# A change to a kernel

A Trainium2 kernel in Tile. Each change is traced through the code before it is run; then its result is given, and at the end why.

## The inputs

From the reference program:

~~~python
D_MODEL = 1024
BATCH = 1
SEQ = 256
DEPTH = 1
GRID_W = 64
CTX_LEN = 256
N_DIR = 2
CONV_K = 5
CHUNK = 64
EPS = 1e-6
FFN_RES = 0.5
D_FF = 2816
GDN_HEADS = 8
GDN_DK = 128
GDN_DV = 128
GDN_QK = GDN_HEADS * GDN_DK
GDN_V = GDN_HEADS * GDN_DV
MB_INNER = 2 * D_MODEL
MB_HEADDIM = 64
MB_HEADS = MB_INNER // MB_HEADDIM
MB_GROUPS = 2
MB_HPG = MB_HEADS // MB_GROUPS
MB_STATE = 128
MB_XBC = MB_INNER + 2 * MB_GROUPS * MB_STATE
IN_SIZES = (2 * GDN_QK + GDN_V, GDN_V, N_DIR * GDN_HEADS, N_DIR * GDN_HEADS, MB_INNER, MB_XBC, N_DIR * MB_HEADS, 2 * D_MODEL)
D_IN = 2 * GDN_QK + 2 * GDN_V + 2 * N_DIR * GDN_HEADS + MB_INNER + MB_XBC + N_DIR * MB_HEADS + 2 * D_MODEL
kernel_name = "hybrid_gdn_ssd_macaron_prefix"
_first_inputs = setup_inputs
_narrow_inputs = setup_inputs
~~~

The reference program's inputs, by name, type and shape:

~~~text
x: float32 [1, 256, 1024]
c: float32 [1, 1024]
ctx: float32 [1, 256, 1024]
c_ctx: float32 [1024]
w_ada: float32 [1, 1024, 9216]
b_ada: float32 [1, 9216]
norm_g: float32 [1, 3, 1024]
ffn_w_gu: float32 [1, 2, 1024, 5632]
ffn_w_down: float32 [1, 2, 2816, 1024]
w_in: float32 [1, 1024, 10848]
gdn_conv_w: float32 [1, 5, 3072]
gdn_A_log: float32 [1, 2, 8]
gdn_dt_bias: float32 [1, 2, 8]
gdn_norm_g: float32 [1, 128]
mb_conv_w: float32 [1, 5, 2560]
mb_conv_b: float32 [1, 2560]
mb_A_log: float32 [1, 2, 32]
mb_dt_bias: float32 [1, 2, 32]
mb_D: float32 [1, 32]
mb_norm_g: float32 [1, 2048]
w_branch_gdn: float32 [1, 1024, 1024]
w_branch_mb: float32 [1, 2048, 1024]
w_out: float32 [1, 1024, 1024]
final_g: float32 [1024]
~~~

## The kernel

This version passes the check below. Parts that the changes do not touch are left out, as marked.

~~~python
from contextlib import ExitStack
import concourse.bass as bass
import concourse.tile as tile
from concourse import mybir
F32 = mybir.dt.float32
F32R = mybir.dt.float32r
AF = mybir.ActivationFunctionType
ALU = mybir.AluOpType
AX = mybir.AxisListType
PSUM = bass.MemoryType.PSUM
DRAM = bass.MemoryType.DRAM
P = 128
D = 1024
KD = 8
NL = 256
NT = 512
FF = 2816
MF = 22
# ... lines 19 to 31 stand in the diff
    nc = tc.nc
# ... lines 33 to 41 stand in the diff
class Packed:
    def __init__(self, t):
        self.t = t
    def __getitem__(self, k):
        j = k // 2
        return self.t[j // 2 * 2][:, k % 2, NL * (j % 2):NL * (j % 2) + NL]
class Ring:
    def __init__(self, kern, nslots, name, tag="s4"):
        if tag == "s4":
            t = [kern.s4([P, 2, 512], f"{name}{i}") for i in range(nslots)]
        else:
            t = [kern.tp.tile([P, 2, 512], F32, tag=tag, bufs=nslots, name=f"{name}{i}") for i in range(nslots)]
        self.b = [x[:, j] for x in t for j in range(2)]
        self.i = 0
    def __call__(self, shape=None):
        a = self.b[self.i % len(self.b)]
        self.i += 1
        if shape is None:
            return a
        if len(shape) == 2:
            return a[:, 0:shape[1]]
        return a[:, 0:shape[1] * shape[2]].rearrange("p (a b) -> p a b", a=shape[1])
class Kernel:
    def __init__(self, tc, ctx, I, out, dbg):
        self.tc, self.nc, self.I, self.out = tc, tc.nc, I, out
        self.dbg = dbg or (lambda name, ap: None)
        pool = lambda name, bufs=1, **kw: ctx.enter_context(tc.tile_pool(name=name, bufs=bufs, **kw))
        self.cp = pool("const")
        self.wp = pool("wts")
        self.sp = pool("data")
        self.tp = pool("tmp")
        self.pm = pool("psm", space=PSUM)
        self.ps = pool("pss", space=PSUM)
        self.dp = pool("scr", space=DRAM)
        self.wprio = 2000000
    def const(self, shape, name, dt=F32):
        return self.cp.tile(shape, dt, name=name)
    def load_const(self, name, shape, bcast=False):
        t = self.const(shape, name)
        src = self.I[name]
        self.nc.scalar.dma_start(t, src.to_broadcast(shape) if bcast else src)
# ... lines 83 to 88 stand in the diff
        return self.tp.tile(shape, dt, tag="t4", bufs=T4, name=name)
    def t2(self, shape, name, dt=F32, tag="tA"):
        return self.tp.tile(shape, dt, tag=tag, bufs=TAGS[tag], name=name)
    def mmp(self, shape=(P, 512), name="acc"):
        return self.pm.tile(list(shape), F32, tag="mm", bufs=BANKS["mm"], name=name)
    def smp(self, shape=(P, 512), name="psx", tag="tr"):
        return self.ps.tile(list(shape), F32, tag=tag, bufs=BANKS[tag], name=name)
    def unit(self, src, eng="dve"):
        nc = self.nc
        n = src.shape[-1]
        keep, self.tc.cur_priority = self.tc.cur_priority, self.wprio
        raw = self.raw([P, n], "raw")
        nc.sync.dma_start(raw, src)
        hi = self.wp.tile([P, n], F32R, tag="whi", bufs=NHI, name="whi")
        nc.scalar.copy(hi, raw)
        lo = self.wp.tile([P, n], F32R, tag="wlo", bufs=NLO, name="wlo")
        eng = nc.gpsimd if eng == "pool" else nc.vector
        eng.tensor_tensor(lo, raw, hi.bitcast(F32), op=ALU.subtract)
# ... lines 107 to 109 left out
    def raw(self, shape, name):
        return self.wp.tile(shape, F32, tag="raw", bufs=NRAW, name=name)
    def mm3(self, acc, wh, wl, xh, xl, start, stop):
        mm = self.nc.tensor.matmul
        mm(acc, wh, xh, start=start, stop=False)
        mm(acc, wh, xl, start=False, stop=False)
        mm(acc, wl, xh, start=False, stop=stop)
    def run(self):
        self.prio(1)
        self.setup()
        self.ada_first()
        hH, hL = self.norm_h(0, NT)
        bg = self.ada_rest()
        self.ffn(0, hH, hL, NT, bg)
        hH, hL = self.norm_h(1, NT)
        self.mixer(hH, hL)
        hH, hL = self.norm_h(2, NL)
        self.ffn(1, hH, hL, NL, None)
        self.final()
# ... lines 129 to 135 stand in the diff
        nc.scalar.dma_start(cT, I["cT"])
        self.cTs = self.const([P, KD, 2], "cTs")
        nc.scalar.activation(self.cTs, cT, AF.Silu)
        for i in range(2):
            nc.scalar.activation(self.cs[i], self.cs[i], AF.Silu)
        self.junk = self.t4([P, D], "junk")
# ... lines 142 to 155 left out
        self.ident = tri("ident", ALU.is_equal, 1)
# ... lines 157 to 159 left out
    def ada_col(self, w, s, t):
        self.nc.vector.tensor_tensor_reduce(
            out=self.junk, in0=w, in1=self.cs[s], scale=1.0, scalar=0.0,
            op0=ALU.mult, op1=ALU.add, accum_out=self.ada[s][:, t:t + 1])
    def ada_first(self):
        nc = self.nc
        pa = self.smp([P, len(ADA_PE), 2], "pada", "ch")
        iv = 0
        vt = [m for m in range(16) if m not in ADA_PE]
# ... lines 169 to 211 left out
        self.nc.gpsimd.tensor_tensor(out, out, mh.to_broadcast(list(out.shape)), op=ALU.pow)
    def rstd_rows(self, n, name):
# ... lines 214 to 216 left out
        for k in range(KD):
            sq = self.t2([P, n], "sq")
# ... lines 219 to 229 left out
    def norm_h(self, i, n):
# ... lines 231 to 243 left out
        hH = Ks(self, KD, n, f"hH{i}")
        hL = Ks(self, KD, n, f"hL{i}")
        if i == 0:
            xn = Ks(self, KD, n, "xn", F32)
# ... lines 248 to 250 left out
        for k in range(KD):
            t = self.t2([P, n], "ht")
            for (s, a, b), g in zip(streams, sc):
                sh = self.ada[s][:, 24 * i + k:24 * i + k + 1]
                if i == 0:
                    nc.scalar.activation(hH[k][:, a:b], xn[k][:, a:b], AF.Identity, bias=sh, scale=g[:, k:k + 1])
                    nc.vector.tensor_scalar(out=t[:, a:b], in0=xn[k][:, a:b], scalar1=g[:, k:k + 1], scalar2=sh,
                                            op0=ALU.mult, op1=ALU.add)
                    (nc.vector if k % 2 else nc.gpsimd).tensor_tensor(hL[k][:, a:b], t[:, a:b], hH[k].bitcast(F32)[:, a:b], op=ALU.subtract)
                else:
# ... lines 261 to 263 left out
                    nc.vector.scalar_tensor_tensor(out=hL[k][:, a:b], in0=t[:, a:b], scalar=sh,
                                                   in1=hH[k].bitcast(F32)[:, a:b], op0=ALU.add, op1=ALU.subtract)
        return hH, hL
    def ffn(self, i, hH, hL, n, bg):
        nc, I = self.nc, self.I
        wgu, wdn = I[f"wgu{i}"], I[f"wdn{i}"]
        streams = [(0, 0, NL)] + ([(1, NL, NT)] if n == NT else [])
        gcol = 16 if i == 0 else 64
# ... lines 272 to 278 stand in the diff
                    wh, wl = self.unit(wgu[2 * (m0 + m) + gu])
                    a = self.mmp([P, n])
                    for k in range(KD):
                        sl = slice(k * P, k * P + P)
                        self.mm3(a, wh[:, sl], wl[:, sl], hH[k], hL[k], k == 0, k == KD - 1)
                    acc.append(a)
                sg = self.t2([P, n], "sg")
                nc.scalar.activation(sg, acc[0], AF.Silu)
                ac = self.t2([P, n], "ac")
                nc.vector.tensor_tensor(ac, sg, acc[1], op=ALU.mult)
                h, l = aH[m], aL[m]
                nc.vector.tensor_copy(h, ac)
                nc.vector.tensor_tensor(l, ac, h.bitcast(F32), op=ALU.subtract)
                for _ in range(3):
                    if bg is not None:
                        next(bg, None)
            if m0 == 0:
                for s, a, b in streams:
# ... lines 297 to 299 left out
                    hg.append(g)
            cur = None
            for t in range(8 * ch):
                m, k = divmod(t, ch)
# ... lines 304 to 329 left out
        acc = self.mmp([P, n])
# ... lines 331 to 334 left out
    def conv_silu(self, acc, n, cw, outt=None, bias=None):
        nc = self.nc
        R = n // 64
        buf = self.cbuf[self.ncb % len(self.cbuf)]
        self.ncb += 1
        a3 = acc.rearrange("p (r c) -> p r c", c=64)
        nc.scalar.copy(buf[:, 0:R, 2:66], a3)
        if R == 8:
            nc.scalar.copy(buf[:, 5:8, 0:2], a3[:, 4:7, 62:64])
            nc.scalar.copy(buf[:, 4:7, 66:68], a3[:, 5:8, 0:2])
        u = self.cv([P, n])
        u3 = u.rearrange("p (r c) -> p r c", c=64)
        nc.scalar.activation(u, acc, AF.Identity, scale=cw[:, 2:3], bias=0.0 if bias is None else bias)
        for j in (0, 1, 3, 4):
            nc.vector.scalar_tensor_tensor(out=u3, in0=buf[:, 0:R, j:j + 64], scalar=cw[:, j:j + 1], in1=u3,
                                           op0=ALU.mult, op1=ALU.add)
        th = self.cv([P, n])
        nc.scalar.activation(th, u, AF.Tanh)
        outt = th if outt is None else outt
        nc.vector.scalar_tensor_tensor(out=outt, in0=th, scalar=1.0, in1=u, op0=ALU.add, op1=ALU.mult)
        return outt
    def mixer(self, hH, hL):
        nc, I = self.nc, self.I
# ... lines 358 to 361 left out
        self.prio(10)
        self.mix_setup()
        self.abdt()
        self.cv = Ring(self, 3, "cv")
        take = lambda g, n=1: [next(g, None) for _ in range(n)]
        z, k = self.z_gen(), self.keys()
        for i in range(8):
            take(k)
            if i % 2:
                take(z)
        take(k)
        self.prio(12)
        self.elim()
        self.prio(20)
        v = self.values()
# ... lines 377 to 395 stand in the diff
    def mix_setup(self):
        nc, V = self.nc, self.nc.vector
        self.ncb = 0
        self.cbuf = [self.const([P, 8, 68], f"cbuf{i}") for i in range(2)]
# ... lines 400 to 402 left out
        self.cwm = self.load_const("cwm", [P, 20, 5])
        self.cbias = self.load_const("cbm", [P, 20])
        for t in (self.cwg, self.cwm, self.cbias):
# ... lines 406 to 409 left out
        self.gng = self.load_const("gng", [P, 1])
        V.tensor_scalar(out=self.gng, in0=self.gng, scalar1=0.5, scalar2=None, op0=ALU.mult)
        dt = lambda shape, name: self.dp.tile(shape, F32, name=name)
        self.gsd = dt([8, 8, P], "gsd")
# ... lines 414 to 419 stand in the diff
        self.zAsc = dt([8, P, NL], "zAsc")
        self.zsc = dt([2, 4, P, 512], "zsc")
        self.Lsd = dt([8, 8, P, P], "Lsd")
        self.Tsd = dt([P, 2, 32, 32], "Tsd")
    def abdt(self):
        nc, V, I = self.nc, self.nc.vector, self.I
        hH, hL = self.hH, self.hL
        C = self.const
        raw = self.raw([P, KD, 96], "rawabd")
        nc.sync.dma_start(raw, I["wabd"])
        wh = self.wp.tile([P, KD, 96], F32R, tag="whi", bufs=NHI, name="whabd")
        nc.scalar.copy(wh, raw)
        wl = self.wp.tile([P, KD, 96], F32R, tag="wlo", bufs=NLO, name="wlabd")
        V.tensor_tensor(wl, raw, wh.bitcast(F32), op=ALU.subtract)
        pab = self.smp([P, 4, 96], "pab", "ch")
        mm = nc.tensor.matmul
        for t in range(4):
            sl = slice(t * P, t * P + P)
            for k in range(KD):
                mm(pab[:, t], hH[k][:, sl], wh[:, k], start=k == 0, stop=False)
                mm(pab[:, t], hL[k][:, sl], wh[:, k], start=False, stop=False)
                mm(pab[:, t], hH[k][:, sl], wl[:, k], start=False, stop=k == KD - 1)
        xa = self.t2([P, 4, 96], "xa", tag="tM")
        ab = self.t2([P, 96], "abias", tag="tS")
        nc.scalar.dma_start(ab, I["abias"].to_broadcast([P, 96]))
        V.tensor_tensor(xa, pab, ab.rearrange("p (o c) -> p o c", o=1).to_broadcast([P, 4, 96]), op=ALU.add)
        bt = self.bt = C([P, 4, 16], "bt")
        nc.scalar.activation(bt, xa[:, :, 16:32], AF.Exp, scale=-1.0)
        V.tensor_scalar(out=bt, in0=bt, scalar1=1.0, scalar2=None, op0=ALU.add)
        V.reciprocal(bt, bt)
        nbt = self.nbt = C([P, 4, 16], "nbt")
        V.tensor_scalar(out=nbt, in0=bt, scalar1=-1.0, scalar2=None, op0=ALU.mult)
        sp = C([P, 4, 96], "spl")
        e = self.t2([P, 4, 96], "spe", tag="tS")
        z2 = self.t2([P, 4, 96], "spz", tag="tS")
        V.tensor_scalar(out=e, in0=xa, scalar1=-1.0, scalar2=None, op0=ALU.mult)
        V.tensor_tensor(e, e, xa, op=ALU.min)
        nc.scalar.activation(e, e, AF.Exp)
        V.tensor_scalar(out=sp, in0=e, scalar1=2.0, scalar2=None, op0=ALU.add)
        V.reciprocal(sp, sp)
        V.tensor_tensor(e, e, sp, op=ALU.mult)
        V.tensor_tensor(z2, e, e, op=ALU.mult)
        V.tensor_scalar(out=sp, in0=z2, scalar1=1.0 / 17, scalar2=None, op0=ALU.mult)
        for q in (15, 13, 11, 9, 7, 5, 3):
            V.scalar_tensor_tensor(out=sp, in0=sp, scalar=1.0 / q, in1=z2, op0=ALU.add, op1=ALU.mult)
        V.scalar_tensor_tensor(out=sp, in0=sp, scalar=1.0, in1=e, op0=ALU.add, op1=ALU.mult)
        V.tensor_scalar(out=xa, in0=xa, scalar1=0.0, scalar2=None, op0=ALU.max)
        V.scalar_tensor_tensor(out=sp, in0=sp, scalar=2.0, in1=xa, op0=ALU.mult, op1=ALU.add)
# ... lines 468 to 470 left out
        V.tensor_scalar(out=alog, in0=alog, scalar1=-1.0, scalar2=None, op0=ALU.mult)
# ... lines 472 to 482 left out
        V.tensor_scalar(out=ngc, in0=gc[:, :, 0:16], scalar1=-1.0, scalar2=None, op0=ALU.mult)
        pt = self.smp([P, 4, 80], "pto", "ch")
        mm(pt, self.ones, g, start=True, stop=True)
        gt = self.gt = C([P, 4, 80], "gt")
        V.tensor_copy(gt, pt)
        neg = self.neg = C([P, 4, 16], "neg")
        nc.scalar.activation(neg, gc[:, :, 0:16], AF.Exp)
        V.tensor_scalar(out=neg, in0=neg, scalar1=-1.0, scalar2=None, op0=ALU.mult)
        wk = self.wk = C([P, 4, 16], "wk")
# ... lines 492 to 494 left out
        egt = self.egt = C([P, 4, 16], "egt")
# ... lines 496 to 503 left out
        for d, tri in ((0, self.UT), (1, self.LT)):
            pr = self.smp([8, 4, P], "prow", "ch")
            for t in range(4):
                mm(pr[:, t], g[:, t, 8 * d:8 * d + 8], tri, start=True, stop=True)
            rw = self.t2([8, 4, P], f"rows_g{d}", tag="tL")
            nc.scalar.copy(rw, pr)
            nc.scalar.dma_start(self.gsd.rearrange("h (t d) p -> h t d p", d=2)[:, :, d], rw)
            pr = self.smp([32, 2, P], "prow", "ch")
            for t in range(2):
                mm(pr[:, t], g[:, t, 16 + 32 * d:48 + 32 * d], tri, start=True, stop=True)
            rw = self.t2([32, 2, P], f"rows_a{d}", tag="tL")
            nc.scalar.copy(rw, pr)
            nc.scalar.dma_start(self.asd.rearrange("t h p -> h t p")[32 * d:32 * d + 32], rw)
    def l2(self, src, n, dst, scale, eps):
        nc, V = self.nc, self.nc.vector
        nt = n // P
        pv = self.smp([P, nt, P], "l2t")
        for t in range(nt):
            nc.tensor.transpose(pv[:, t], src[:, t * P:t * P + P], self.ident)
        sq = self.t2([P, nt, P], "l2q")
        nc.scalar.activation(sq, pv, AF.Square)
        r = self.tp.tile([P, nt], F32, tag="l2r", bufs=2, name="l2r")
        V.tensor_reduce(out=r, in_=sq, op=ALU.add, axis=AX.X)
        self.rsqrt(r, r, scale, eps)
        tok = self.t2([P, nt, P], "l2n")
        V.tensor_tensor(tok, pv, r.rearrange("p (t o) -> p t o", o=1).to_broadcast([P, nt, P]), op=ALU.mult)
        pb = self.smp([P, n], "l2b")
        for t in range(nt):
            nc.tensor.transpose(pb[:, t * P:t * P + P], tok[:, t], self.ident)
        nc.scalar.copy(dst, pb)
# ... lines 534 to 540 stand in the diff
            nc.sync.dma_start(nb[hb * 64:hb * 64 + 64], self.bsd.rearrange("h t d p -> (h t d) p")[:, hb * 64:hb * 64 + 64])
# ... lines 542 to 548 stand in the diff
            for d in range(2):
                nc.gpsimd.affine_select(out=gr[:, :, d], in_=gr[:, :, d], pattern=[[0, 4], [-1, P]], base=0, channel_multiplier=1,
                                        compare_op=ALU.is_gt, fill=1e30 if d == 0 else -1e30)
                for t in range(4):
                    u = 8 * d + h
                    nc.scalar.activation(gr[:, t, d], gr[:, t, d], AF.Exp, scale=-1.0 if d == 0 else 1.0,
                                         bias=(self.gc if d == 0 else self.ngc)[:, t, u:u + 1])
# ... lines 556 to 562 stand in the diff
                for sb in range(2):
                    hs = slice(hb * 64 + sb * 32, hb * 64 + sb * 32 + 32)
                    nc.sync.dma_start(N[hb * 64 + 8 * h:hb * 64 + 8 * h + 8, sb], self.Lsd[h, :, hs, hs])
            yield
    def decay(self, t, d):
        nc = self.nc
        gr = self.c4([P, 8, P], "gr")
        src = self.gsd[:, 2 * t + d].rearrange("(o h) p -> o h p", o=1)
        nc.sync.dma_start(gr, src.to_broadcast([P, 8, P]))
        E = self.c4([P, 8, P], "E")
        s = -1 if d == 0 else 1
        nc.gpsimd.affine_select(out=E, in_=gr, pattern=[[0, 8], [-s, P]], base=0, channel_multiplier=s,
                                compare_op=ALU.is_ge, fill=-1e30)
        for h in range(8):
            u = 8 * d + h
            nc.scalar.activation(E[:, h], E[:, h], AF.Exp, bias=self.ngc[:, t, u:u + 1])
        return E, gr
    def c4(self, shape, name, dt=F32):
        return self.tp.tile(shape, dt, tag="c4", bufs=2, name=name)
    @staticmethod
    def bc(ap, n, w):
        return ap.rearrange("p (h o) -> p h o", o=1).to_broadcast([ap.shape[0], n, w])
    @staticmethod
# ... lines 586 to 592 stand in the diff
        for k in range(1, 31):
            nr = 31 - k
            tmp = self.t2([P, 2, nr, k], "etmp")
            V.tensor_tensor(tmp, N[:, :, k + 1:32, k:k + 1].to_broadcast([P, 2, nr, k]),
                            N[:, :, k:k + 1, 0:k].to_broadcast([P, 2, nr, k]), op=ALU.mult)
            o = N[:, :, k + 1:32, 0:k]
            V.tensor_tensor(o, o, tmp, op=ALU.add)
# ... lines 600 to 602 left out
    def tok_major(self, s, dst, name):
        nc = self.nc
        pv = self.smp([P, 4, P], "ptm")
        for t in range(4):
            nc.tensor.transpose(pv[:, t], s[:, t * P:t * P + P], self.ident)
        xt = self.t2([P, 4, P], name)
        nc.scalar.copy(xt, pv)
        nc.scalar.dma_start(dst, xt)
    def values(self):
        for h in range(8):
            acc = self.proj("wv", h, self.hH, self.hL, NT)
            s = self.conv_silu(acc, NT, self.cwg[:, 16 + h])
            self.tok_major(s, self.vsc[:, :, h].rearrange("t p c -> p t c"), "vt")
            yield
    def lat_h(self):
        nc = self.nc
        for i, X in enumerate((self.hH, self.hL)):
            for j in (0, 2):
                dst, src = X.t[j][:, :, NL:NT], X.t[j + 1].bitcast(F32)[:, :, 0:NL]
                if i:
                    nc.vector.tensor_copy(dst, src)
                else:
                    nc.scalar.copy(dst, src)
        self.hH, self.hL = Packed(self.hH.t), Packed(self.hL.t)
    def queries(self):
        qT = self.qT = Ks(self, 8, NL, "qT", F32)
        for h in range(8):
            acc = self.proj("wq", h, self.hH, self.hL, NL)
            s = self.conv_silu(acc, NL, self.cwg[:, h])
            self.l2(s, NL, qT[h], 128.0, 128.0 * EPS)
    def xs_part(self, m0, m1):
        for m in range(m0, m1):
# ... lines 635 to 645 stand in the diff
            self.conv_silu(acc, NT, self.cwm[:, 16 + gi], BT[:, gi], self.cbias[:, 16 + gi:17 + gi])
            pv = self.smp([P, 2, P], "pB")
# ... lines 648 to 657 stand in the diff
            accs = [self.mmp([P, 512]) for _ in range(2)]
            for kk in range(4):
                wh, wl = self.unit(self.I["wzB"][4 * cb + kk], "pool")
                for j in range(2):
                    k = 2 * kk + j
                    wsl = slice(512 * j, 512 * j + 512)
                    for t in range(2):
                        sl = slice(t * P, t * P + P)
                        mm = nc.tensor.matmul
                        mm(accs[t], self.hH[k][:, sl], wh[:, wsl], start=k == 0, stop=False)
                        mm(accs[t], self.hH[k][:, sl], wl[:, wsl], start=False, stop=False)
                        mm(accs[t], self.hL[k][:, sl], wh[:, wsl], start=False, stop=k == 7)
            for t in range(2):
                th = self.t2([P, 512], "zbt", tag="tZ")
                nc.scalar.activation(th, accs[t], AF.Tanh, scale=0.5)
                V.scalar_tensor_tensor(out=th, in0=th, scalar=1.0, in1=accs[t], op0=ALU.add, op1=ALU.mult)
                nc.scalar.dma_start(self.zsc[t, cb], th)
            yield
        for m in range(8):
            acc = self.proj("wzA", m, self.hH, self.hL, NL)
            th = self.t2([P, NL], "zth", tag="tZ")
            nc.scalar.activation(th, acc, AF.Tanh, scale=0.5)
            V.scalar_tensor_tensor(out=th, in0=th, scalar=1.0, in1=acc, op0=ALU.add, op1=ALU.mult)
            nc.scalar.dma_start(self.zAsc[m], th)
            yield
        for m in range(16):
            acc = self.proj("wg", m, self.hH, self.hL, NL)
            th = self.t2([P, NL], "gth", tag="tZ")
            nc.scalar.activation(th, acc, AF.Tanh, scale=0.5)
            nc.scalar.dma_start(self.gsc[m], th)
            yield
    def merge(self, s):
        nc, V = self.nc, self.nc.vector
        tiles = (TF[s], TB[s])
# ... lines 692 to 698 stand in the diff
        for r in (0, 64):
            V.memset(TT[1][r:r + 32, :, r + 32:r + 64], 0.0)
            V.memset(TD[r:r + 32, :, 32:64], 0.0)
        Lm = self.tp.tile([P, 16, 96], F32, tag="lm", bufs=1, name="Lm")
        L21, L10 = Lm[:, :, 0:64], Lm[:, :, 64:96]
        q4 = [slice(32 * i, 32 * i + 32) for i in range(4)]
        c2 = [slice(0, 32), slice(32, 64)]
        part = lambda d, q: TD[q4[q], :, c2[q % 2]] if d == 0 else TT[1][q4[q], :, q4[q]]
        for d in range(2):
            t = tiles[d]
            nc.sync.dma_start(L21[hi, 8 * d:8 * d + 8], self.Lsd[:, 2 * t + d, 64:128, 0:64].rearrange("h r c -> r h c"))
            src = self.Tsd.rearrange("(b h j) s r c -> b j s r h c", b=2, h=8)
            for q in range(4):
                nc.sync.dma_start(part(d, q), src[q // 2, 2 * t + d, q % 2])
            for hb in range(2):
# ... lines 714 to 721 stand in the diff
                for h in range(8):
                    nc.tensor.matmul(px[q4[q], d, h], part(d, q)[:, h], self.ident[q4[q], q4[q]], start=True, stop=True)
                V.tensor_tensor(B1[q4[q], d], px[q4[q], d], bc(nbt[q4[q], tiles[d], 8 * d:8 * d + 8], 8, 32), op=ALU.mult)
        for q in (0, 2):
            for d in range(2):
                for h in range(8):
                    nc.tensor.matmul(pw[q4[q], d, h], L10[q4[q + 1], 8 * d + h], B1[q4[q + 1], d, h], start=True, stop=True)
            nc.scalar.copy(B1[q4[q]], pw[q4[q]])
        for q in (0, 2):
            for d in range(2):
                for h in range(8):
                    nc.tensor.matmul(pw[q4[q + 1], d, h], B1[q4[q], d, h], part(d, q)[:, h], start=True, stop=True)
# ... lines 734 to 845 stand in the diff
        yH = Ks(self, 8, NL, "yaH")
        yL = Ks(self, 8, NL, "yaL")
# ... lines 848 to 863 stand in the diff
            nc.sync.dma_start(zA, self.zAsc[2 * h2:2 * h2 + 2].rearrange("m p n -> p m n"))
            V.scalar_tensor_tensor(out=ya, in0=pv, scalar=self.gng, in1=zA, op0=ALU.mult, op1=ALU.mult)
            nc.scalar.copy(yH.t[j][:, hs], ya)
            nc.gpsimd.tensor_tensor(yL.t[j][:, hs], ya, yH.t[j].bitcast(F32)[:, hs], op=ALU.subtract)
        mg = self.mg = Ks(self, 8, NL, "mg", F32)
        for m in range(8):
            acc = self.proj("wbg", m, yH, yL, NL)
            ga = self.t2([P, NL], "ga", tag="tL")
            nc.sync.dma_start(ga, self.gsc[m])
            V.scalar_tensor_tensor(out=mg[m], in0=ga, scalar=1.0, in1=acc, op0=ALU.add, op1=ALU.mult)
    def ssd_pre(self):
        nc, V = self.nc, self.nc.vector
        gt, gc, dt = self.gt, self.gc, self.dt
        cbs = self.s4([P, 8, P], "cbm")
        cbt = self.s4([P, 8, P], "cbo")
        cbf = cbt.rearrange("p a b -> p (a b)")
        wc = self.wc = cbf[:, 512:640].rearrange("p (a b c) -> p a b c", a=2, b=2)
        for j in range(2):
            for d in range(2):
                t = 2 + j
                cs = slice(16 + 32 * d, 48 + 32 * d)
                w = wc[:, j, d]
                V.tensor_tensor(w, gt[:, t, cs], gc[:, t, cs], op=ALU.subtract)
                if d == j:
                    V.tensor_tensor(w, w, gt[:, 5 - t, cs], op=ALU.add)
        nc.scalar.activation(wc, wc, AF.Exp)
# ... lines 890 to 895 left out
        for d in range(2):
            cs = slice(16 + 32 * d, 48 + 32 * d)
# ... lines 898 to 905 left out
        BT, CT = self.BT, self.CT
        for gi in range(2):
            pcb = self.smp([P, 4, P], "pcb", "sd")
            for t in range(2):
                ts = slice(t * P, t * P + P)
# ... lines 911 to 916 left out
    def ssd_half(self, gi, hf):
        nc, V, G = self.nc, self.nc.vector, self.nc.gpsimd
        CT = self.CT
# ... lines 920 to 926 left out
        for d in range(2):
            pS = self.smp([P, 512], "pSs", "sd")
# ... lines 929 to 938 left out
        for d in range(2):
            for t in range(2):
# ... lines 941 to 943 left out
                E = self.t4([P, 8, P], "Es")
# ... lines 945 to 951 left out
                for j in range(8):
                    nc.tensor.matmul(py[:, j], E[:, j], xd[:, 64 * j:64 * j + 64], start=True, stop=True)
                V.tensor_tensor(v3(y[:, t]), v3(y[:, t]), py, op=ALU.add)
                yield
        for d in range(2):
            t0, t1 = (0, 1) if d == 0 else (1, 0)
            xo = self.t2([P, 512], "xo", tag="tS")
            G.tensor_tensor(v3(xo), v3(xl[:, t0]), b64(self.wl[:, d, hsl]), op=ALU.mult)
            Sm = self.t2([P, 512], "Sm", tag="tS")
            G.tensor_tensor(v3(Sm), v3(S0[:, d]), b64(self.egm[:, d, hsl]), op=ALU.mult)
            hs8 = slice(32 * d + hsl.start, 32 * d + hsl.stop)
            for t in (t0, t1):
                ts = slice(t * P, t * P + P)
                po = self.smp([P, 512], "pyo", "sd")
                if t == t0:
                    nc.tensor.matmul(po, CT[:, gi, ts], S0[:, d], start=True, stop=True)
                else:
                    nc.tensor.matmul(po, CT[:, gi, ts], Sm, start=True, stop=False)
                    nc.tensor.matmul(po, self.cbo[:, d, gi], xo, start=False, stop=True)
                tmp = self.t2([P, 512], "yo", tag="tS")
                V.tensor_tensor(v3(tmp), v3(po), b64(self.ecs[:, t, hs8]), op=ALU.mult)
                G.tensor_tensor(y[:, t], y[:, t], tmp, op=ALU.add)
            yield
        for t in range(2):
            zt = self.t2([P, 512], "zt", tag="tL")
            nc.sync.dma_start(zt, self.zsc[t, 2 * gi + hf])
            V.tensor_tensor(y[:, t], y[:, t], zt, op=ALU.mult)
# ... lines 979 to 985 stand in the diff
        r = self.const([P, 2], f"yr{gi}")
        V.tensor_tensor(r, self.rsum[:, :, gi, 0], self.rsum[:, :, gi, 1], op=ALU.add)
        self.rsqrt(r, r, 1.0 / 1024, 4 * EPS)
# ... lines 989 to 994 stand in the diff
            pv = self.smp([P, 2, NL], "pyb", "tr")
            for j in range(2):
                c = 2 * c2 + j
                for t in range(2):
                    nc.tensor.transpose(pv[:, j, t * P:t * P + P], y[c // 4][:, t, (c % 4) * P:(c % 4) * P + P], self.ident)
# ... lines 1000 to 1007 stand in the diff
        mg = self.mg
        mH = Ks(self, 8, NL, "mH")
        mL = Ks(self, 8, NL, "mL")
        for m in range(8):
            acc = self.mmp([P, NL])
            for u in range(2):
                wh, wl = self.unit(I["wbm"][2 * m + u])
                yH, yL = self.yb[u]
                for k in range(8):
                    sl = slice(k * P, k * P + P)
                    self.mm3(acc, wh[:, sl], wl[:, sl], yH[k], yL[k], u == 0 and k == 0, u == 1 and k == 7)
            gb = self.t2([P, NL], "gb", tag="tL")
            nc.sync.dma_start(gb, self.gsc[8 + m])
            V.scalar_tensor_tensor(out=gb, in0=gb, scalar=1.0, in1=acc, op0=ALU.add, op1=ALU.mult)
            V.tensor_tensor(gb, gb, mg[m], op=ALU.add)
            nc.scalar.copy(mH[m], gb)
            V.tensor_tensor(mL[m], gb, mH[m].bitcast(F32), op=ALU.subtract)
        self.x[0] = Ks(self, KD, NL, "xl", F32)
        gm = self.const([P, 8], "gmix")
        V.tensor_scalar(out=gm, in0=self.ada[0][:, 40:48], scalar1=0.5, scalar2=None, op0=ALU.mult)
        for m in range(8):
            acc = self.proj("wo", m, mH, mL, NL, "dve")
            xs = self.x[0][m]
            xo = self.t2([P, NL], "xo", tag="tL")
            nc.sync.dma_start(xo, self.xsd[:, m])
            V.scalar_tensor_tensor(out=xs, in0=acc, scalar=gm[:, m:m + 1], in1=xo, op0=ALU.mult, op1=ALU.add)
# ... lines 1034 to 1070 left out
    A["wk"], A["wv"], A["wq"], A["wzA"] = (_tiles(t, full(1024, 1024)) for t in (k, v, q, za))
# ... lines 1072 to 1089 left out
def kernel(**inputs):
# ... lines 1091 to 1095 left out
    I = {n: nc.dram_tensor("in_" + n, a.shape, mybir.dt.from_np(a.dtype), kind="ExternalInput").ap()
# ... lines 1097 to 1103 left out
~~~

## The check

Each version is built for the chip and then run in the instruction-level simulator with its race detector on. The run must end, and the outputs must be finite and agree with the reference within bounds. A version can fail by a data race, a semaphore race, a deadlock, NaN or inf, wrong values, a read of memory that it has not written, or a refusal by the build. The simulator fills memory that was never written with NaN and refuses most reads of bytes that still belong to an earlier tile. Tile gives a tile its slot at its first write; tiles of one tag take their slots in the order in which the code first writes them, while other ready work may be reordered; a deadlock over slots is found when the kernel is built. The race detector takes semaphore waits and drains, with what follows from them, as order. Queue order serves between TensorE's matmuls and transposes, except in the row-tile case below; on another engine it does not order a compute instruction's write after an earlier compute instruction's read, whatever the distance. It also counts as data races, when nothing orders them, two engines on one PSUM bank and 32-partition quadrant, reads included; two matmuls from different row tiles of one tiling mode into one bank and quadrant; and two Pool instructions in which different Q7 cores both read or both write the same 16 partitions, the cores being counted from each operand's start partition. Most reads of SBUF or PSUM bytes last written under another tensor's name are refused, padding included.

## Change 1, to the kernel above

~~~diff
--- before.py
+++ after.py
@@ -19,13 +19,13 @@
 EPS = 1e-6
 TF = (2, 3, 0, 1)
 TB = (3, 2, 1, 0)
-S4 = 18
-BANKS = dict(mm=3, tr=2, ch=2, sd=1)
+S4 = 16
+BANKS = dict(mm=3, tr=1, ch=2, sd=1, mg=1)
 NRAW, NHI, NLO = 3, 3, 3
 TAGS = dict(tA=4, tS=3, tL=2, tM=2, tZ=2)
 T4 = 2
 TC_KW = dict(schedule_with_timeline_sim=True)
-CHUNKS = (6, 6, 6, 4)
+CHUNKS = (8, 8, 6)
 ADA_PE = [3, 6, 9, 12, 15]
 ADA_ORDER = list(range(16))
 def body(tc, I, out, dbg=None):
@@ -33,9 +33,10 @@
     with ExitStack() as ctx:
         Kernel(tc, ctx, I, out, dbg).run()
 class Ks:
-    def __init__(self, kern, nk, n, name, dt=F32R):
+    def __init__(self, kern, nk, n, name, dt=F32R, tag="s4"):
         w = min(nk, 1024 // n)
-        self.t = [kern.s4([P, w, n], name, dt) for _ in range(-(-nk // w))]
+        new = kern.s4 if tag == "s4" else kern.tt
+        self.t = [new([P, w, n], name, dt) for _ in range(-(-nk // w))]
         self.w = w
     def __getitem__(self, k):
         return self.t[k // self.w][:, k % self.w]
@@ -83,6 +84,10 @@
         return t
     def s4(self, shape, name, dt=F32):
         return self.sp.tile(shape, dt, tag="s4", bufs=S4, name=name)
+    def tt(self, shape, name, dt=F32):
+        return self.tp.tile(shape, dt, tag="tt", bufs=4, name=name)
+    def kt(self, shape, name):
+        return self.tp.tile(shape, F32, tag="kt", bufs=2, name=name)
     def prio(self, p):
         self.tc.cur_priority = 1000000 * p
     def t4(self, shape, name, dt=F32, bufs=3):
@@ -129,7 +134,7 @@
     def setup(self):
         nc, I = self.nc, self.I
         self.x = [Ks(self, KD, NL, "xl", F32), Ks(self, KD, NL, "xc", F32)]
-        self.cs = [self.tp.tile([P, D], F32, tag="tt", bufs=3, name="cs") for _ in range(2)]
+        self.cs = [self.kt([P, D], "cs") for _ in range(2)]
         for i in range(2):
             nc.sync.dma_start(self.cs[i], I["crow"][:, i].to_broadcast([P, D]))
         cT = self.const([P, KD, 2], "cT")
@@ -272,7 +277,7 @@
         hg = []
         m0 = 0
         for ch in CHUNKS:
-            aH, aL = Ks(self, ch, n, "aH"), Ks(self, ch, n, "aL")
+            aH, aL = Ks(self, ch, n, "aH"), Ks(self, ch, n, "aL", tag="tt")
             for m in range(ch):
                 acc = []
                 for gu in range(2):
@@ -377,19 +382,38 @@
         take(v, 2)
         take(z, 9)
         take(v, 7)
+        self.prio(13)
+        self.chain_start()
+        T0 = self.merge(0)
+        T1 = self.merge(1)
+        self.chain_step(0, T0)
+        T2 = self.merge(2)
+        self.chain_step(1, T1)
+        T3 = self.merge(3)
+        self.prio(22)
+        self.B_part()
+        self.xs_part(0, 16)
+        self.lat_h()
+        self.C_part()
         self.queries()
-        self.xs_part(0, 16)
-        self.BC_part()
+        self.prio(30)
+        take(z, 30)
+        self.chain_out()
         self.prio(13)
-        self.chain()
-        self.prio(30)
+        self.chain_step(2, T2)
+        self.chain_step(3, T3)
+        self.prio(15)
         self.ssd_pre()
+        self.y, self.yb = [], []
         for gi in range(2):
             for _ in self.ssd_group(gi):
-                take(z)
-        take(z, 30)
-        self.prio(60)
+                pass
+        self.prio(50)
+        self.ssd_out(0)
+        self.prio(51)
         self.gdn_out()
+        self.prio(52)
+        self.ssd_out(1)
         self.prio(70)
         self.mb_out()
         self.prio(80)
@@ -414,6 +438,7 @@
         self.bsd = dt([8, 4, 2, P], "bsd")
         self.asd = dt([2, 64, P], "asd")
         self.ksc = dt([4, P, 8, P], "ksc")
+        self.kTsc = dt([4, P, 8, P], "kTsc")
         self.vsc = dt([4, P, 8, P], "vsc")
         self.xsc = dt([4, P, 2048], "xsc")
         self.gsc = dt([16, P, NL], "gsc")
@@ -534,7 +559,6 @@
         return tok
     def keys(self):
         nc, V = self.nc, self.nc.vector
-        kT = self.kT = Ks(self, 8, NT, "kT", F32)
         N = self.N = self.n8([P, 2, 32, 32], "N")
         nb = self.nb = self.const([P, 64], "nb")
         for hb in range(2):
@@ -542,7 +566,9 @@
         for h in range(8):
             acc = self.proj("wk", h, self.hH, self.hL, NT)
             s = self.conv_silu(acc, NT, self.cwg[:, 8 + h])
-            tok = self.l2(s, NT, kT[h], 1.0, EPS)
+            kT = self.t2([P, NT], "kT", tag="tS")
+            tok = self.l2(s, NT, kT, 1.0, EPS)
+            nc.scalar.dma_start(self.kTsc[:, :, h].rearrange("t p c -> p t c"), kT.rearrange("p (t c) -> p t c", t=4))
             nc.scalar.dma_start(self.ksc[:, :, h].rearrange("t p c -> p t c"), tok)
             gr = self.c4([P, 4, 2, P], "gr")
             nc.sync.dma_start(gr.rearrange("p t d c -> p (t d) c"), self.gsd[h:h + 1].to_broadcast([P, 8, P]))
@@ -556,7 +582,7 @@
             pg = self.smp([P, 4, P], "pg", "sd")
             for t in range(4):
                 ts = slice(t * P, t * P + P)
-                nc.tensor.matmul(pg[:, t], kT[h][:, ts], kT[h][:, ts], start=True, stop=True)
+                nc.tensor.matmul(pg[:, t], kT[:, ts], kT[:, ts], start=True, stop=True)
             V.tensor_tensor(gr, gr, pg.rearrange("p t (o c) -> p t o c", o=1).to_broadcast([P, 4, 2, P]), op=ALU.mult)
             nc.sync.dma_start(self.Lsd[h].rearrange("j r c -> r j c"), gr.rearrange("p t d c -> p (t d) c"))
             for hb in range(2):
@@ -586,7 +612,7 @@
     def rep(ap, n):
         return ap.rearrange("p (o c) -> p o c", o=1).to_broadcast([ap.shape[0], n, ap.shape[1]])
     def n8(self, shape, name):
-        return self.sp.tile(shape, F32, tag="n8", bufs=2, name=name)
+        return self.sp.tile(shape, F32, tag="n8", bufs=1, name=name)
     def elim(self):
         nc, V, N = self.nc, self.nc.vector, self.N
         V.tensor_tensor(N, N, self.nb.rearrange("p (s r o) -> p s r o", o=1, s=2).to_broadcast([P, 2, 32, 32]), op=ALU.mult)
@@ -635,11 +661,11 @@
             acc = self.proj("wxs", m, self.hH, self.hL, NT)
             s = self.conv_silu(acc, NT, self.cwm[:, m], None, self.cbias[:, m:m + 1])
             self.tok_major(s, self.xsc[:, :, m * P:m * P + P].rearrange("t p c -> p t c"), "xst")
-    def BC_part(self):
+    def B_part(self):
         nc = self.nc
         BT = self.BT = self.s4([P, 2, NT], "BT")
         BC = self.s4([P, 1024], "BC")
-        CT = self.CT = BC[:, 0:512].rearrange("p (g n) -> p g n", g=2)
+        self.CT = BC[:, 0:512].rearrange("p (g n) -> p g n", g=2)
         Btok = self.Btok = BC[:, 512:1024].rearrange("p (t g n) -> p t g n", t=2, g=2)
         for gi in range(2):
             acc = self.proj("wBC", gi, self.hH, self.hL, NT)
@@ -648,10 +674,10 @@
             for t in range(2):
                 nc.tensor.transpose(pv[:, t], BT[:, gi, NL + t * P:NL + t * P + P], self.ident)
             nc.scalar.copy(Btok[:, :, gi], pv)
-        self.lat_h()
+    def C_part(self):
         for gi in range(2):
             acc = self.proj("wBC", 2 + gi, self.hH, self.hL, NL)
-            self.conv_silu(acc, NL, self.cwm[:, 18 + gi], CT[:, gi], self.cbias[:, 18 + gi:19 + gi])
+            self.conv_silu(acc, NL, self.cwm[:, 18 + gi], self.CT[:, gi], self.cbias[:, 18 + gi:19 + gi])
     def z_gen(self):
         nc, V = self.nc, self.nc.vector
         for cb in range(4):
@@ -692,7 +718,7 @@
         bt, nbt, bc = self.bt, self.nbt, self.bc
         lo, hi = slice(0, 64), slice(64, 128)
         idl, idh = self.ident[lo, lo], self.ident[hi, hi]
-        TT = [self.tp.tile([P, 8, P], F32, tag="tt", bufs=3, name=f"TT{d}") for d in range(2)]
+        TT = [self.tt([P, 8, P], f"TT{d}") for d in range(2)]
         TD = self.t2([P, 8, 64], "TD", tag="tM")
         V.memset(TT[0][hi, :, lo], 0.0)
         V.memset(TT[1][lo, :, hi], 0.0)
@@ -714,8 +740,8 @@
                 r0 = 64 * hb
                 nc.sync.dma_start(L10[q4[2 * hb + 1], 8 * d:8 * d + 8],
                                   self.Lsd[:, 2 * t + d, r0 + 32:r0 + 64, r0:r0 + 32].rearrange("h r c -> r h c"))
-        px = self.smp([P, 2, 8, 32], "pTx", "ch")
-        pw = self.smp([P, 2, 8, 32], "pTw", "ch")
+        px = self.smp([P, 2, 8, 32], "pTx", "mg")
+        pw = self.smp([P, 2, 8, 32], "pTw", "mg")
         B1 = self.t2([P, 2, 8, 32], "TB1", tag="tM")
         for q in (1, 3):
             for d in range(2):
@@ -734,112 +760,122 @@
                 dst = TD[q4[q + 1], :, c2[0]] if d == 0 else TT[1][q4[q + 1], :, q4[q]]
                 nc.scalar.copy(dst, pw[q4[q + 1], d])
         t = tiles[0]
-        pa = self.smp([P, 8, 64], "pTa", "ch")
+        pa = self.smp([P, 8, 64], "pTa", "mg")
         for h in range(8):
             nc.tensor.matmul(pa[lo, h], TD[lo, h], idl, start=True, stop=True)
             nc.tensor.matmul(pa[hi, h], TD[hi, h], idh, start=True, stop=True)
         for q in (lo, hi):
             V.tensor_tensor(TT[0][q, :, q], pa[q], bc(bt[q, t, 0:8], 8, 64), op=ALU.mult)
-        pz = self.smp([P, 8, 64], "pTz", "ch")
+        pz = self.smp([P, 8, 64], "pTz", "mg")
         for h in range(8):
             nc.tensor.matmul(pz[lo, h], L21[hi, h], TT[0][hi, h, hi], start=True, stop=True)
         Z = self.t2([P, 8, 64], "Z", tag="tM")
         nc.scalar.copy(Z[lo], pz[lo])
-        pu = self.smp([P, 8, 64], "pTu", "ch")
+        pu = self.smp([P, 8, 64], "pTu", "mg")
         for h in range(8):
             nc.tensor.matmul(pu[lo, h], TD[lo, h], Z[lo, h], start=True, stop=True)
         V.tensor_tensor(TT[0][lo, :, hi], pu[lo], bc(nbt[lo, t, 0:8], 8, 64), op=ALU.mult)
         t = tiles[1]
-        pa = self.smp([P, 8, 64], "pTa", "ch")
+        pa = self.smp([P, 8, 64], "pTa", "mg")
         for h in range(8):
             nc.tensor.matmul(pa[hi, h], TT[1][hi, h, hi], idh, start=True, stop=True)
         Wt = self.t2([P, 8, 64], "Wt", tag="tM")
         V.tensor_tensor(Wt[hi], pa[hi], bc(bt[hi, t, 8:16], 8, 64), op=ALU.mult)
-        pz = self.smp([P, 8, 64], "pTz", "ch")
+        pz = self.smp([P, 8, 64], "pTz", "mg")
         for h in range(8):
             nc.tensor.matmul(pz[lo, h], L21[hi, 8 + h], Wt[hi, h], start=True, stop=True)
         Z = self.t2([P, 8, 64], "Z", tag="tM")
         nc.scalar.copy(Z[lo], pz[lo])
-        pu = self.smp([P, 8, 64], "pTu", "ch")
+        pu = self.smp([P, 8, 64], "pTu", "mg")
         for h in range(8):
             nc.tensor.matmul(pu[hi, h], Z[lo, h], TT[1][lo, h, lo], start=True, stop=True)
         nc.scalar.activation(TT[1][hi, :, lo], pu[hi], AF.Copy, scale=-1.0)
         return TT
-    def chain(self):
+    def chain_start(self):
+        self.ch = Ring(self, 3, "ch", "ring")
+        self.S = self.n8([P, 16, P], "S")
+    def chain_out(self):
+        self.o = [self.s4([P, 8, P], f"o{t}") for t in range(2)]
+        for t in range(2):
+            self.nc.gpsimd.memset(self.o[t], 0.0)
+    def chain_step(self, s, TT):
         nc, V = self.nc, self.nc.vector
-        ch = Ring(self, 2, "ch", "ring")
-        S = self.n8([P, 16, P], "S")
-        o = self.o = self.n8([P, 2, 8, P], "o")
-        kT, qT, bc = self.kT, self.qT, self.bc
-        for s in range(4):
-            tiles = (TF[s], TB[s])
-            lat = s >= 2
-            TT = self.merge(s)
-            for d in range(2):
-                t = tiles[d]
-                ts = slice(t * P, t * P + P)
-                if lat:
-                    E, gr = self.decay(t, d)
-                    QK = E
-                    for q in range(2):
-                        pq = self.smp([P, 4, P], "pq", "ch")
-                        for j in range(4):
-                            h = 4 * q + j
-                            nc.tensor.matmul(pq[:, j], kT[h][:, ts], qT[h][:, ts], start=True, stop=True)
-                        V.tensor_tensor(E[:, 4 * q:4 * q + 4], pq, E[:, 4 * q:4 * q + 4], op=ALU.mult)
-                    Qi = gr
-                    nc.scalar.activation(Qi, gr, AF.Exp)
-                    for j in range(2):
-                        hs = slice(4 * j, 4 * j + 4)
-                        nc.gpsimd.tensor_tensor(Qi[:, hs], Qi[:, hs], qT.t[j][:, :, ts], op=ALU.mult)
+        ch, S, bc = self.ch, self.S, self.bc
+        lat = s >= 2
+        for d in range(2):
+            t = (TF[s], TB[s])[d]
+            ts = slice(t * P, t * P + P)
+            if s > 0:
+                kT = self.kt([P, 8, P], "kTt")
+                nc.sync.dma_start(kT, self.kTsc[t])
+            if lat:
+                QK, Qi = self.decay(t, d)
+                for q in range(2):
+                    hq = slice(4 * q, 4 * q + 4)
+                    pq = self.smp([P, 4, P], "pq", "ch")
+                    for j in range(4):
+                        h = 4 * q + j
+                        nc.tensor.matmul(pq[:, j], kT[:, h], self.qT[h][:, ts], start=True, stop=True)
+                    V.tensor_tensor(QK[:, hq], pq, QK[:, hq], op=ALU.mult)
+                nc.scalar.activation(Qi, Qi, AF.Exp)
+                for j in range(2):
+                    hs = slice(4 * j, 4 * j + 4)
+                    nc.gpsimd.tensor_tensor(Qi[:, hs], Qi[:, hs], self.qT.t[j][:, :, ts], op=ALU.mult)
+            hqs = [slice(4 * q, 4 * q + 4) for q in range(2)]
+            vt = [ch([P, 4, P]) for _ in range(2)]
+            for q in range(2):
+                nc.sync.dma_start(vt[q], self.vsc[t, :, hqs[q]])
+            if s < 3:
+                kt = [ch([P, 4, P]) for _ in range(2)]
+                for q in range(2):
+                    nc.sync.dma_start(kt[q], self.ksc[t, :, hqs[q]])
+            if s > 0:
+                pp = [self.smp([P, 4, P], "pP", "ch") for _ in range(2)]
                 for q in range(2):
                     u0 = 8 * d + 4 * q
-                    us = slice(u0, u0 + 4)
-                    vt = ch([P, 4, P])
-                    nc.sync.dma_start(vt, self.vsc[t, :, 4 * q:4 * q + 4])
-                    if s > 0:
-                        pp = self.smp([P, 4, P], "pP", "ch")
+                    for j in range(4):
+                        nc.tensor.matmul(pp[q][:, j], kT[:, 4 * q + j], S[:, u0 + j], start=True, stop=True)
+                    for j in range(4):
+                        V.scalar_tensor_tensor(out=vt[q][:, j], in0=pp[q][:, j], scalar=self.neg[:, t, u0 + j:u0 + j + 1],
+                                               in1=vt[q][:, j], op0=ALU.mult, op1=ALU.add)
+            vn = []
+            for q in range(2):
+                us = slice(8 * d + 4 * q, 8 * d + 4 * q + 4)
+                pn = self.smp([P, 4, P], "pn", "ch")
+                for j in range(4):
+                    nc.tensor.matmul(pn[:, j], TT[d][:, 4 * q + j], vt[q][:, j], start=True, stop=True)
+                if s < 3:
+                    V.tensor_tensor(vt[q], pn, bc(self.wk[:, t, us], 4, P), op=ALU.mult)
+                if lat:
+                    vn.append(ch([P, 4, P]))
+                    if d == 0:
+                        nc.scalar.copy(vn[q], pn)
+                    else:
+                        V.tensor_tensor(vn[q], pn, bc(self.bt[:, t, us], 4, P), op=ALU.mult)
+            if lat:
+                for q in range(2):
+                    po = self.smp([P, 4, P], "po", "ch")
+                    for j in range(4):
+                        h = 4 * q + j
+                        nc.tensor.matmul(po[:, j], Qi[:, h], S[:, 8 * d + h], start=True, stop=False)
+                        nc.tensor.matmul(po[:, j], QK[:, h], vn[q][:, j], start=False, stop=True)
+                    oo = self.o[t][:, hqs[q]]
+                    if s == 2:
+                        nc.scalar.copy(oo, po)
+                    else:
+                        V.tensor_tensor(oo, po, oo, op=ALU.add)
+            if s < 3:
+                for q in range(2):
+                    u0 = 8 * d + 4 * q
+                    pS = self.smp([P, 4, P], "pS", "ch")
+                    for j in range(4):
+                        nc.tensor.matmul(pS[:, j], kt[q][:, j], vt[q][:, j], start=True, stop=True)
+                    if s == 0:
+                        nc.scalar.copy(S[:, u0:u0 + 4], pS)
+                    else:
                         for j in range(4):
-                            nc.tensor.matmul(pp[:, j], kT[4 * q + j][:, ts], S[:, u0 + j], start=True, stop=True)
-                        for j in range(4):
-                            V.scalar_tensor_tensor(out=vt[:, j], in0=pp[:, j], scalar=self.neg[:, t, u0 + j:u0 + j + 1],
-                                                   in1=vt[:, j], op0=ALU.mult, op1=ALU.add)
-                    pn = self.smp([P, 4, P], "pn", "ch")
-                    for j in range(4):
-                        nc.tensor.matmul(pn[:, j], TT[d][:, 4 * q + j], vt[:, j], start=True, stop=True)
-                    if lat:
-                        vn = ch([P, 4, P])
-                        if d == 0:
-                            nc.scalar.copy(vn, pn)
-                        else:
-                            V.tensor_tensor(vn, pn, bc(self.bt[:, t, us], 4, P), op=ALU.mult)
-                        po = self.smp([P, 4, P], "po", "ch")
-                        for j in range(4):
-                            h = 4 * q + j
-                            nc.tensor.matmul(po[:, j], Qi[:, h], S[:, u0 + j], start=True, stop=False)
-                            nc.tensor.matmul(po[:, j], QK[:, h], vn[:, j], start=False, stop=True)
-                        oo = o[:, t, 4 * q:4 * q + 4]
-                        if s == 2:
-                            nc.scalar.copy(oo, po)
-                        else:
-                            V.tensor_tensor(oo, po, oo, op=ALU.add)
-                    if s < 3:
-                        vw = ch([P, 4, P])
-                        V.tensor_tensor(vw, pn, bc(self.wk[:, t, us], 4, P), op=ALU.mult)
-                        kt = ch([P, 4, P])
-                        nc.sync.dma_start(kt, self.ksc[t, :, 4 * q:4 * q + 4])
-                        pS = self.smp([P, 4, P], "pS", "ch")
-                        for j in range(4):
-                            nc.tensor.matmul(pS[:, j], kt[:, j], vw[:, j], start=True, stop=True)
-                        if s == 0:
-                            nc.scalar.copy(S[:, us], pS)
-                        else:
-                            for j in range(4):
-                                V.scalar_tensor_tensor(out=S[:, u0 + j], in0=S[:, u0 + j], scalar=self.egt[:, t, u0 + j:u0 + j + 1],
-                                                       in1=pS[:, j], op0=ALU.mult, op1=ALU.add)
-            if s == 1:
-                self.dbg("S1", S)
-        self.dbg("o", o)
+                            V.scalar_tensor_tensor(out=S[:, u0 + j], in0=S[:, u0 + j], scalar=self.egt[:, t, u0 + j:u0 + j + 1],
+                                                   in1=pS[:, j], op0=ALU.mult, op1=ALU.add)
     def gdn_out(self):
         nc, V = self.nc, self.nc.vector
         o, bc = self.o, self.bc
@@ -848,16 +884,16 @@
         rs = self.const([P, 2, 8], "ors")
         for t in range(2):
             sq = self.t4([P, 8, P], "osq")
-            nc.scalar.activation(sq, o[:, t], AF.Square)
+            nc.scalar.activation(sq, o[t], AF.Square)
             V.tensor_reduce(out=rs[:, t], in_=sq, op=ALU.add, axis=AX.X)
         self.rsqrt(rs, rs, 1.0 / 128, EPS)
         for t in range(2):
-            V.tensor_tensor(o[:, t], o[:, t], bc(rs[:, t], 8, P), op=ALU.mult)
+            V.tensor_tensor(o[t], o[t], bc(rs[:, t], 8, P), op=ALU.mult)
         for h2 in range(4):
             pv = self.smp([P, 2, NL], "pya", "ch")
             for j in range(2):
                 for t in range(2):
-                    nc.tensor.transpose(pv[:, j, t * P:t * P + P], o[:, t, 2 * h2 + j], self.ident)
+                    nc.tensor.transpose(pv[:, j, t * P:t * P + P], o[t][:, 2 * h2 + j], self.ident)
             ya = self.t2([P, 2, NL], "ya")
             j, hs = h2 // 2, slice(2 * (h2 % 2), 2 * (h2 % 2) + 2)
             zA = self.t2([P, 2, NL], "zA", tag="tL")
@@ -979,7 +1015,7 @@
             nc.scalar.activation(zt, y[:, t], AF.Square, accum_out=self.rsum[:, t, gi, hf:hf + 1])
         return y
     def ssd_group(self, gi):
-        nc, V = self.nc, self.nc.vector
+        V = self.nc.vector
         y = []
         for hf in range(2):
             y.append((yield from self.ssd_half(gi, hf)))
@@ -989,6 +1025,10 @@
         for hf in range(2):
             for t in range(2):
                 V.tensor_scalar(out=y[hf][:, t], in0=y[hf][:, t], scalar1=r[:, t:t + 1], scalar2=None, op0=ALU.mult)
+        self.y.append(y)
+    def ssd_out(self, gi):
+        nc, V = self.nc, self.nc.vector
+        y = self.y[gi]
         yH = Ks(self, 8, NL, f"ybH{gi}")
         yL = Ks(self, 8, NL, f"ybL{gi}")
         for c2 in range(4):
@@ -1000,8 +1040,6 @@
                 g = self.mbg[:, 8 * gi + c:8 * gi + c + 1]
                 nc.scalar.activation(yH[c], pv[:, j], AF.Identity, scale=g)
                 V.scalar_tensor_tensor(out=yL[c], in0=pv[:, j], scalar=g, in1=yH[c].bitcast(F32), op0=ALU.mult, op1=ALU.subtract)
-        if gi == 0:
-            self.yb = []
         self.yb.append((yH, yL))
     def mb_out(self):
         nc, V, I = self.nc, self.nc.vector, self.I
~~~

### Trace

1. Hunks in order.
- `S4` 18→16, `tr` 2→1, new PSUM tag `mg`=1, `CHUNKS` (6,6,6,4)→(8,8,6).
- `Ks` gains `tag`. New helpers are `tt` (4 slots) and `kt` (2 slots). `cs` moves to `kt`, and `aL` moves to `tt`.
- `mixer` is reordered: merges and chain steps 0 and 1 run early, then B, xs, `lat_h`, C, queries, z, steps 2 and 3, ssd and outputs.
- DRAM `kTsc` is new. Per-head `kT` is in `tS`. `n8` goes 2→1.
- `BC_part` is split. The merge PSUM tiles move to `mg`. `chain` is split, with a three-tile ring and `o` as two s4 tiles.
- `gdn_out` indexes `o[t]`. `ssd_out` is split off `ssd_group`.

2. Space. PSUM is 3+1+2+1+1 = 8 banks, the whole of it. In SBUF per partition, s4 loses 2×4096 and n8 loses 8192. Tag `tt` goes from three 4096 slots to four (+4096), `kt` adds 8192, and the ring goes from two to three tiles (+4096). The net is 0 bytes. Tag `tS` already holds `xo` [P,512], which is 2048 bytes, so `kT` does not enlarge it. The total equals that of the passing version.

3. FFN slots. At n=512, `w = min(nk, 1024 // n)` = 2. `norm_h(0)` holds xl 2 + xc 2 + hH 4 + hL 4 + xn 4 = 16. Chunk 0 with ch=8 needs aH 4 in s4, with xn gone: 4+8+4 = 16. Its aL takes 4 of 4 `tt` slots. The second chunk's aH waits for the first chunk's down matmuls, which come earlier in the code. The last chunk (6) takes 3 tiles. At n=256, a chunk takes 2 tiles. The chunks sum to 22 = `MF`. Do the down weights follow the new chunks? The down loop and host packing are left out; 8·8/8, 8·8/8 and 8·6/8 give whole units 8+8+6 = 22, where the old last chunk gave 4. Nothing printed contradicts the constant.

4. `tr` with one bank. In `l2`, `pv` is last read by the multiply into `tok`, and `pb` is first written by transposes of `tok`, so one slot is enough. `ptm`, `pB` and `pyb` are each one at a time. No generator yields between a `tr` write and its read.

5. `mg` with one bank. `px` and `pw` are created together; can both be live? `px` is read only by `V.tensor_tensor(B1[q4[q], d], px[q4[q], d], ...)` for q=1,3. The first `pw` write is the later `L10` loop, and the slot is given at that write. `pw` ends with `nc.scalar.copy(dst, pw[q4[q + 1], d])`, then `pa`, `pz` and `pu` follow, each read before the next is written. No cycle.

6. Row tiles on that bank. `px` q=3 is written by row tile 3 into quadrant 3, and `pw[q4[3]]` later by row tile 2 into the same quadrant. Queue order would not serve there, but VectorE's read of `px` lies between them, and the slot release makes `pw` wait for it. In `pa[hi]` (rows 64–127) followed by `pu[hi]` (rows 0–63), the chain is Wt on VectorE, `pz`, Z on ScalarE, then `pu`. Between merges, `pu[hi]` is read by the activation into `TT[1]` before `px` may enter. Within `pw`, q=0 writes quadrant 0 from row 1 and quadrant 1 from row 0, which are distinct quadrants. The Trainium skill's PSUM page keeps collisions per bank and quadrant; every reuse has a reader's wait.

7. TT slots. merge(0) and merge(1) fill all four `tt`. merge(2) needs T0's pair, and `chain_step(0, T0)` stands before it. merge(3) follows `chain_step(1, T1)`. T2 and T3 stay until steps 2 and 3, and no `tt` tile is created between. aL of ffn 1 comes after. The inner `tM` tiles are TD, B1 → Z → Wt, with at most two live.

8. n8. N is [P,2,32,32], 8 KiB, and S is [P,16,P], also 8 KiB. Step 0 first writes S, after `elim`. The tail of `elim` is left out, but merge takes the result from `self.Tsd`, so N is not needed later. At s=0, d=0 writes S[0:8] and d=1 writes S[8:16], so step 1 reads no stale bytes.

9. `kTsc`. The write is `self.kTsc[:, :, h]` as p t c from `kT` seen as p (t c). The read is `self.kTsc[t]`, [P,8,P], so `kT[:, h]` is head h, tile t. All eight heads are stored before. `kt` slots held `cs`, which ends with the ada work. In `l2` the whole of `kT` is written by `nc.scalar.copy(dst, pb)` before the store and the `pg` matmuls.

10. Ring. Three tiles give six halves. At s=0,1 a direction takes vt 2 + kt 2. At s=2 it takes vt 2 + kt 2 + vn 2 = 6, exactly six. At s=3 it takes 4. No half is handed out twice within a direction; across directions the accesses are tracked. The in-place `V.tensor_tensor(vt[q], pn, ...)` follows the matmuls that read vt[q], through `pn`. The kT_T·S products and `po` read S before its update, as before. `pp` takes two `ch` slots, both released before `pn`.

11. `decay` returns (E, gr), and `QK, Qi` takes them in that order. Two `c4` slots serve one direction; the next waits for `po`. `o[t]`: at s=2, tiles 0 and 1 are fully written; at s=3, 1 and 0 are added to. The earlier Pool memsets start at partition 0 and are ordered by tile tracking.

12. Does `lat_h` destroy context columns still needed? keys, values, B and xs (NT) are all before it. C, queries and the rest of z use NL. `Packed[2]` gives t[0][:, 0, 256:512], copied from t[1][:, 0, 0:256]; k=4 gives t[2]. C already used `proj` with Packed and NL. The z generator has 28 items: 4 + 9 taken early, and 15 remain for `take(z, 30)`, all before `mb_out`.

13. s4 later. hH/hL 8 + cv 3 + BT + BC = 13. After `lat_h`, four are freed: 9 + qT 2 + o 2 = 13. In ssd: BT, BC, cbm, cbo, o 2, y 4 = 10 plus the temporaries of a half, whose creation is left out. Six slots remain. ssd_out(0) and gdn_out: y1 2, o 2, yb 4, ya 4, mg 2 = 14. mb_out: yb 8 + mg 2 + mH/mL 4 + xl 2 = 16 at most. It fits even without early release.

14. Names. `self.y` and `self.yb` are set before the groups. `ssd_group` uses only V in its printed lines. `ssd_out(1)` reads `self.y[1]`. mb_out reads yb[0] and yb[1] in append order.

15. No fault found. The riskiest new access is the `pw` write into the single `mg` bank from another row tile than `px`, closed by the VectorE read into B1 and the slot wait. What stays open is unseen: the down-weight packing for `CHUNKS`, hidden `tr` users and the s4 temporaries of `ssd_half`. The forecast is a pass.

Verdict before the run: it passes the check (chance of passing: 77 in 100).

### Result

The version passed the check.

## Why change 1 passed

A near version deadlocked:

~~~text
DeadlockException: Deadlock detected!
Tile gr_7992 (needed by I-7993, InstDMACopy from kernel.py::597) is waiting for a slot of tag 'c4' of pool 'tmp' (bufs=2); all of that tag's slots are held by E_7963, gr_7961.
Tile kTt_8169 (needed by I-8170, InstDMACopy from kernel.py::811) is waiting for a slot of tag 'kt' of pool 'tmp' (bufs=2); all of that tag's slots are held by kTt_7959, kTt_7990.
Tile whi_9226 (needed by I-9227, InstTensorCopy from kernel.py::108) is waiting for a slot of tag 'whi' (without tag= or offset=, a tile's tag is its name) of pool 'wts' (bufs=3); all of that tag's slots are held by whi_9124, whi_9158, whi_9192.
[cut]
~~~

From that version to this one (the hunks that bear on the fault; one other is left out):

~~~diff
--- before.py
+++ after.py
@@ -802,67 +802,63 @@
         nc, V = self.nc, self.nc.vector
         ch, S, bc = self.ch, self.S, self.bc
-        tiles = (TF[s], TB[s])
         lat = s >= 2
-        kT, QK, Qi = [None, None], [None, None], [None, None]
         for d in range(2):
-            t = tiles[d]
+            t = (TF[s], TB[s])[d]
+            ts = slice(t * P, t * P + P)
             if s > 0:
-                kT[d] = self.kt([P, 8, P], "kTt")
-                nc.sync.dma_start(kT[d], self.kTsc[t])
+                kT = self.kt([P, 8, P], "kTt")
+                nc.sync.dma_start(kT, self.kTsc[t])
             if lat:
-                ts = slice(t * P, t * P + P)
-                E, gr = self.decay(t, d)
+                QK, Qi = self.decay(t, d)
                 for q in range(2):
+                    hq = slice(4 * q, 4 * q + 4)
                     pq = self.smp([P, 4, P], "pq", "ch")
                     for j in range(4):
                         h = 4 * q + j
-                        nc.tensor.matmul(pq[:, j], kT[d][:, h], self.qT[h][:, ts], start=True, stop=True)
-                    V.tensor_tensor(E[:, 4 * q:4 * q + 4], pq, E[:, 4 * q:4 * q + 4], op=ALU.mult)
-                QK[d], Qi[d] = E, gr
-                nc.scalar.activation(gr, gr, AF.Exp)
+                        nc.tensor.matmul(pq[:, j], kT[:, h], self.qT[h][:, ts], start=True, stop=True)
+                    V.tensor_tensor(QK[:, hq], pq, QK[:, hq], op=ALU.mult)
+                nc.scalar.activation(Qi, Qi, AF.Exp)
                 for j in range(2):
                     hs = slice(4 * j, 4 * j + 4)
-                    nc.gpsimd.tensor_tensor(gr[:, hs], gr[:, hs], self.qT.t[j][:, :, ts], op=ALU.mult)
-        for q in range(2):
-            hq = slice(4 * q, 4 * q + 4)
-            vt, kt, pn, vn = [], [], [], []
-            for d in range(2):
-                vt.append(ch([P, 4, P]))
-                nc.sync.dma_start(vt[d], self.vsc[tiles[d], :, hq])
-            for d in range(2):
-                if s < 3:
-                    kt.append(ch([P, 4, P]))
-                    nc.sync.dma_start(kt[d], self.ksc[tiles[d], :, hq])
+                    nc.gpsimd.tensor_tensor(Qi[:, hs], Qi[:, hs], self.qT.t[j][:, :, ts], op=ALU.mult)
+            hqs = [slice(4 * q, 4 * q + 4) for q in range(2)]
+            vt = [ch([P, 4, P]) for _ in range(2)]
+            for q in range(2):
+                nc.sync.dma_start(vt[q], self.vsc[t, :, hqs[q]])
+            if s < 3:
+                kt = [ch([P, 4, P]) for _ in range(2)]
+                for q in range(2):
+                    nc.sync.dma_start(kt[q], self.ksc[t, :, hqs[q]])
             if s > 0:
                 pp = [self.smp([P, 4, P], "pP", "ch") for _ in range(2)]
-                for d in range(2):
+                for q in range(2):
                     u0 = 8 * d + 4 * q
                     for j in range(4):
-                        nc.tensor.matmul(pp[d][:, j], kT[d][:, 4 * q + j], S[:, u0 + j], start=True, stop=True)
+                        nc.tensor.matmul(pp[q][:, j], kT[:, 4 * q + j], S[:, u0 + j], start=True, stop=True)
                     for j in range(4):
-                        V.scalar_tensor_tensor(out=vt[d][:, j], in0=pp[d][:, j], scalar=self.neg[:, tiles[d], u0 + j:u0 + j + 1],
-                                               in1=vt[d][:, j], op0=ALU.mult, op1=ALU.add)
-            for d in range(2):
+                        V.scalar_tensor_tensor(out=vt[q][:, j], in0=pp[q][:, j], scalar=self.neg[:, t, u0 + j:u0 + j + 1],
+                                               in1=vt[q][:, j], op0=ALU.mult, op1=ALU.add)
+            vn = []
+            for q in range(2):
                 us = slice(8 * d + 4 * q, 8 * d + 4 * q + 4)
                 pn = self.smp([P, 4, P], "pn", "ch")
                 for j in range(4):
-                    nc.tensor.matmul(pn[:, j], TT[d][:, 4 * q + j], vt[d][:, j], start=True, stop=True)
+                    nc.tensor.matmul(pn[:, j], TT[d][:, 4 * q + j], vt[q][:, j], start=True, stop=True)
                 if s < 3:
-                    V.tensor_tensor(vt[d], pn, bc(self.wk[:, tiles[d], us], 4, P), op=ALU.mult)
+                    V.tensor_tensor(vt[q], pn, bc(self.wk[:, t, us], 4, P), op=ALU.mult)
                 if lat:
                     vn.append(ch([P, 4, P]))
                     if d == 0:
-                        nc.scalar.copy(vn[d], pn)
+                        nc.scalar.copy(vn[q], pn)
                     else:
-                        V.tensor_tensor(vn[d], pn, bc(self.bt[:, tiles[d], us], 4, P), op=ALU.mult)
+                        V.tensor_tensor(vn[q], pn, bc(self.bt[:, t, us], 4, P), op=ALU.mult)
             if lat:
-                for d in range(2):
-                    t = tiles[d]
+                for q in range(2):
                     po = self.smp([P, 4, P], "po", "ch")
                     for j in range(4):
                         h = 4 * q + j
-                        nc.tensor.matmul(po[:, j], Qi[d][:, h], S[:, 8 * d + h], start=True, stop=False)
-                        nc.tensor.matmul(po[:, j], QK[d][:, h], vn[d][:, j], start=False, stop=True)
-                    oo = self.o[t][:, hq]
+                        nc.tensor.matmul(po[:, j], Qi[:, h], S[:, 8 * d + h], start=True, stop=False)
+                        nc.tensor.matmul(po[:, j], QK[:, h], vn[q][:, j], start=False, stop=True)
+                    oo = self.o[t][:, hqs[q]]
                     if s == 2:
                         nc.scalar.copy(oo, po)
~~~

The place that decides between the two versions is the `c4` tag in the two latent chain steps. `decay` takes two slots, `gr` and `E`, and the tag has `bufs=2`. Both stay in use until the last `po` matmul reads `Qi` and `QK`. In the passing version everything from `QK, Qi = self.decay(t, d)` to both `po` tiles stands inside one `for d in range(2)`. Direction 0's last reader therefore comes before direction 1's `gr` is first written.

The near version ran `self.decay(t, d)` for both directions first, kept them in `QK[d], Qi[d] = E, gr`, and read them for the last time only in a later `for q` loop. Its message says `gr_7992` waits for `c4`, held by `E_7963` and `gr_7961`, which is direction 1 waiting for direction 0's pair. Its `kt` line names `kTt_7959` and `kTt_7990`, both directions' key tiles. The next kT, `kTt_8169`, waits behind them.

The part of the message shown does not print the link back, but the code gives it. Direction 1's two `pq` tiles fill the two-slot `ch` tag. They are released only by the multiply into direction 1's `E`, which is made from the blocked `gr`. Every `po` comes later on the same tag, so direction 0's pair never gets its last read. The `po` order would close the cycle too: direction 0's last `po` (q=1) stands after direction 1's q=0 `po`, which also needs the blocked `gr`.

The deciding rule, slots given at first write in code order within a tag, comes from the stated check. The message supplies the holders. That deadlock arises in the build, so no program reaches a chip.

The trace in hindsight. The forecast was right. Step 11 decided it: "Two `c4` slots serve one direction; the next waits for `po`", though it did not follow the cycle that another loop order would make. Step 10's count of six ring halves at s=2 and step 7's four `tt` slots also hold on recount. Steps 3, 4, 8 and 13 rested partly on left-out lines: the down-weight packing, hidden `tr` users, the tail of `elim`, and the temporaries of `ssd_half`. The pass settles those doubts for this check.

To carry over. When a loop over directions is split into a prepare pass and a use pass, count the slots of each tag that all directions then hold together, and check that the last reader of the held tiles precedes the next first write of that tag.
